# A change to a kernel

A Trainium2 kernel in raw Bass. Each change is traced through the code before it is run; then its result is given, and at the end why.

## The inputs

From the reference program:

~~~python
D_MODEL = 1024
BATCH = 1
SEQ = 256
DEPTH = 2
MEM_LEN = 256
HEAD_DIM = 64
ROPE_THETA = 10000.0
NORM_EPS = 1e-6
BLOCK = 128
SWA_HEADS = 8
SWA_KV_HEADS = 2
SWA_WINDOW = 128
MLA_HEADS = 8
MLA_Q_RANK = 384
MLA_KV_RANK = 256
MLA_NOPE_DIM = 64
MLA_ROPE_DIM = 32
MLA_V_DIM = 64
A_Q = SWA_HEADS * HEAD_DIM
A_KV = SWA_KV_HEADS * HEAD_DIM
EVEN_IN = A_Q + 2 * A_KV + MLA_Q_RANK + MLA_KV_RANK + MLA_ROPE_DIM
EVEN_SPLITS = [A_Q, A_Q + A_KV, A_Q + 2 * A_KV, A_Q + 2 * A_KV + MLA_Q_RANK,
               A_Q + 2 * A_KV + MLA_Q_RANK + MLA_KV_RANK]
EVEN_OUT = SWA_HEADS * HEAD_DIM + MLA_HEADS * MLA_V_DIM
DIL_HEADS = D_MODEL // HEAD_DIM
DIL_PATTERNS = ((128, 1), (512, 4), (2048, 16))
X_HEADS = 4
X_HEAD_DIM = 128
FFN_HIDDEN = -(-8 * D_MODEL // (3 * 256)) * 256
GRID_W = 64
CTX_LEN = 256
EPS = 1e-6
POOL_WINDOWS = (2, 4, 8, 16)
POOL_GROUPS = 4
POOL_GROUP_DIM = D_MODEL // 16
POOL_WIDTH = POOL_GROUPS * POOL_GROUP_DIM
SGU_CHUNK = 128
SGU_HEADS = 4
NA_KH = 8
def setup_inputs(seed=0):
    out = dict(first_inputs(seed))
    for name, value in second_inputs(seed + 1).items():
        if name != "x":
            out[name + "_2"] = value
    return out
def setup_inputs(seed=0):
    import zlib
    import numpy as np
    out = dict(_drawn_inputs(seed))
    spreads = {}
    factors = {'l0_mix_norm': 8.0,
     'l0_sinks': 7.463,
     'l0_q_norm': 8.0,
     'l0_kv_norm': 8.0,
     'l0_x_norm': 8.0,
     'l0_mem_norm': 8.0,
     'l0_ffn_norm': 6.231,
     'l1_mix_norm': 8.0,
     'l1_x_norm': 8.0,
     'l1_mem_norm': 8.0,
     'l1_ffn_norm': 6.571,
     'ctx_2': 21.48,
     'pool_scale_2': 2.708,
     'na_rpb_2': 7.528,
     'c_ctx_2': 8.0}
    for name, (base, spread) in spreads.items():
        noise = np.random.default_rng([zlib.crc32(name.encode()), seed]).standard_normal(out[name].shape)
        drawn = base * np.exp(spread * noise) if base else spread * noise
        out[name] = jnp.asarray(drawn.astype(out[name].dtype))
    for name, factor in factors.items():
        out[name] = (out[name] * factor).astype(out[name].dtype)
    return out
~~~

## The kernel

This version passes the check below. Parts that the changes do not touch are left out, as marked.

~~~python
from contextlib import ExitStack
import numpy as np
import concourse.bass as bass
from concourse import mybir
F32 = mybir.dt.float32
F32R = mybir.dt.float32r
I32 = mybir.dt.int32
ACT = mybir.ActivationFunctionType
ALU = mybir.AluOpType
AX = mybir.AxisListType
P = 128
D = 1024
KD = D // P
S = 256
NB = S // P
NEG = -1.0e30
# ... lines 17 to 20 left out
BANK = 512
SLOT = 2048
RING, PIECE, NFULL = 2 * SLOT, 1024, 8
NSPLIT = 2
# ... lines 25 to 31 stand in the diff
NCONST = _at
NFIRST = CONST_COLS["rot64"][0]
VEC_A = [("l0_mix_norm", 8), ("l0_x_norm", 8), ("l0_mem_norm", 8), ("l0_ffn_norm", 8),
# ... lines 35 to 41 left out
        at = base
# ... lines 43 to 47 left out
def constants():
    c = np.zeros((P, NCONST), np.float32)
    def put(name, a):
        lo, hi = CONST_COLS[name]
        c[:, lo:hi] = a
    put("ident", np.eye(P))
    put("ones", 1.0)
# ... lines 55 to 61 stand in the diff
    for j in range(16):
# ... lines 63 to 73 stand in the diff
    put("window", np.tile(np.where(inside, 0.0, NEG), (2, 4)))
    t = np.arange(S)
    inv = (np.float32(10000.0) ** (-np.arange(16, dtype=np.float32) / np.float32(16))).astype(np.float32)
    row_a = (t // 64).astype(np.float32)[:, None] * inv
    col_a = (t % 64).astype(np.float32)[:, None] * inv
# ... lines 79 to 87 stand in the diff
    put("freq_mla", f)
    spread = np.zeros((P, 4, P))
    for g in range(4):
        spread[32 * g, g] = 1.0
    put("spread", spread.reshape(P, 4 * P))
    return c
def masks():
# ... lines 95 to 98 left out
    n = np.zeros((S, S))
    for window, dil in ((128, 1), (512, 4), (2048, 16)):
        n += (d >= 0) & (d % dil == 0) & (d <= window // dil * dil)
    dil = np.where(n > 0, np.log(np.maximum(n, 1.0)), NEG)
    m = np.stack([causal, swa, dil]).reshape(3, NB, P, S).transpose(2, 0, 1, 3)
    return np.ascontiguousarray(m.reshape(P, 3 * BANK)).astype(np.float32)
def pool_matrices():
    t = np.arange(S)
    a = np.zeros((4, S, S))
    for g, w in enumerate((2, 4, 8, 16)):
        lo, hi = np.clip(t - w // 2, 0, S), np.clip(t + w - w // 2, 0, S)
# ... lines 110 to 113 left out
def build(nc, A, out):
    vcol = vec_columns()
    ctx = ExitStack()
    with ctx:
        def sb(name, shape, dt=F32):
            return ctx.enter_context(nc.sbuf_tensor(name, shape, dt))
        def sem(name):
            return ctx.enter_context(nc.semaphore(name))
# ... lines 122 to 124 left out
        RAW = sb("raw", [P, RING])
# ... lines 126 to 129 left out
        MASK = sb("mask", [P, 3 * BANK])
        CST = sb("cst", [P, NCONST])
        ROPE = sb("rope", [P, 4, S])
        SM = sb("scores", [P, 4, BANK])
        RSTD = sb("rstd", [P, 2 * S])
        PT = sb("probs_t", [P, 2, 2, BANK])
# ... lines 136 to 145 left out
        PST = ctx.enter_context(nc.psum_tensor("pst", [P, BANK], F32))
# ... lines 147 to 152 left out
        def const(name, rows=P):
            lo, hi = CONST_COLS[name]
            return CST[0:rows, lo:hi]
        ident, ones = const("ident"), const("ones")
        row_of_two = [bass.AP(tensor=ident.tensor, offset=ident.offset + e, ap=[[ident.ap[0][0], 2], [0, 64]])
                      for e in range(2)]
        def view(t, base, shape, p0=0, p1=P):
            n = 1
            for x in t.shape[1:]:
                n *= x
            dims, step = [], 1
            for k in reversed(shape):
                dims.insert(0, [step, k])
                step *= k
# ... lines 167 to 172 stand in the diff
            def __init__(self, high, low):
                self.high, self.low = high, low
            def tokens(self, lo, hi):
                return Pair(self.high[:, :, lo:hi], self.low[:, :, lo:hi])
            def tiles(self, lo, hi):
                return Pair(self.high[:, lo:hi, :], self.low[:, lo:hi, :])
# ... lines 179 to 188 left out
        def hr(base, tiles, T):
            return Pair(view(HR, base, (tiles, T)), view(HR, 4096 + base, (tiles, T)))
# ... lines 191 to 244 left out
        def part(src, base, n, at=0):
# ... lines 246 to 361 left out
        pieces, raw_at, landed, after, arrivals = {}, {}, {}, {}, []
# ... lines 363 to 383 left out
        def two_blocks(q, k, mask, v, dst, dv, h, sink=None, past=False):
            lo = 64 * (h % 2) if dv == 64 else 0
# ... lines 386 to 396 left out
        causal, swa, dil = (MASK[:, BANK * i:BANK * (i + 1)] for i in range(3))
# ... lines 398 to 431 left out
        def prob_slots(tasks):
            wide = [MASK[:, 0:BANK], MASK[:, BANK:2 * BANK]] if tasks[0]["nq"] == 1 else []
# ... lines 434 to 444 left out
        cols_full = sem("cols_full")
        cols_free = sem("cols_free")
# ... lines 447 to 452 stand in the diff
        sq_done = sem("sq_done")
        root_done = sem("root_done")
# ... lines 455 to 458 left out
        stored = sem("stored")
# ... lines 460 to 462 left out
        rot_done = sem("rot_done")
# ... lines 464 to 488 left out
        rotated = {}
# ... lines 490 to 495 left out
        def banks(m, T):
            per = BANK // T
            return [list(range(i, min(i + per, m))) for i in range(0, m, per)]
        def arrive(eng):
            eng.drain().then_inc(phase, 1)
        def join(eng, state):
            state["phase"] += 4
            eng.wait_ge(phase, state["phase"])
# ... lines 504 to 512 left out
        sin64, cos64, sin_mla, cos_mla = (table(lambda i: ROPE[:, i, :], i) for i in range(4))
        sin_axial, cos_axial = table(const, "sin_axial"), table(const, "cos_axial")
        swa_raw = [q_t(4, S)[:, 2 * i:2 * i + 2, :] for i in range(2)] + [swa_k]
        mla_raw = [mq[0:96, 2 * i:2 * i + 2, :] for i in range(4)] + [kr]
        dil_raw = [t(8, S)[:, 2 * i:2 * i + 2, :] for t in (q_t, k_t) for i in range(4)]
        na_raw = lambda T: [t(4, n)[:, 2 * i:2 * i + 2, 0:S] for t, n in ((q_t, T), (k_t, 2 * S)) for i in range(2)]
# ... lines 519 to 536 left out
        def _(pe):
# ... lines 538 to 554 left out
            def bank():
                g = st["acc"]
                st["acc"] += 1
                if g >= 4:
                    pe.wait_ge(acc_free[g % 4], g // 4)
                return PSACC[g % 4]
            def need(n):
                if n > waited[0]:
                    pe.wait_ge(stored, n)
# ... lines 564 to 571 left out
            def arriving(groups, ready):
                kt = len(groups[0][0][1])
                for k in range(kt):
                    need(ready(k))
                    for outs in groups:
# ... lines 577 to 581 left out
                        if k == kt - 1:
                            ins.then_inc(acc_full, 1)
# ... lines 584 to 586 left out
            def side_by_side(n, src, kt=KD, ready=None):
                for i in range(n):
                    wh, wl = grid(take(kt, 2 * P), kt, 2 * P)
                    tiles = ([bank(), bank()],) if ready is not None and i == 0 else ([None], [None])
                    for n_group, group in enumerate(tiles):
                        if group[0] is None:
                            group[0] = bank()
                        for k in range(kt):
# ... lines 595 to 598 left out
                            for j, b in enumerate(group):
# ... lines 600 to 605 left out
                                else:
                                    mm(b[:, 0:S], wl[:, k, c], high, start=False, stop=False)
                                    ins = mm(out, wh[:, k, c], two, start=False, stop=k == kt - 1)
                                    if k == kt - 1:
                                        ins.then_inc(acc_full, 1)
                    used()
            def groups_of(groups, ready):
                if ready is None:
                    for g in groups:
                        for dst, triples in g(bank()):
                            ins = product(dst, triples)
                        ins.then_inc(acc_full, 1)
                else:
                    arriving([g(bank()) for g in groups], ready)
            def turned(w, cols, src, kt, T, M=P, ready=None):
                wh, wl = w
                def group(m):
                    return lambda b: [
                        (b[0:M, T * j:T * j + T],
                         [((wh[:, k, cols[i]:cols[i] + M], wl[:, k, cols[i]:cols[i] + M]),
                           (src.high[:, k, 0:T], src.low[:, k, 0:T])) for k in range(kt)])
                        for j, i in enumerate(m)]
                groups_of([group(m) for m in banks(len(cols), T)], ready)
# ... lines 629 to 702 left out
            def mean_square(sq, nt, T, busy=0):
# ... lines 704 to 712 left out
                ins.then_inc(acc_full, 1)
            def spread(T, at=0, dst=PST, to=None, column=False):
                w, sel = T // 4, const("spread")
                to = at if to is None else to
                st["spread"] += 1
                pe.wait_ge(root_done, st["spread"])
# ... lines 719 to 721 left out
                if column:
                    for j in range(4):
                        lo = w * (j % 2)
# ... lines 725 to 730 left out
            def copied(g):
                pe.wait_ge(acc_free[g % 4], g // 4 + 1)
            def rotate(raw, rot, name, g):
                copied(g)
                for r in raw:
                    rotated.setdefault(name, []).append(st["acc"])
                    st["rope"] += 1
                    b = bank()
                    p0, n = r.start_partition(), r.shape[0]
                    for j in range(r.shape[1]):
                        ins = mm(b[p0:p0 + n, S * j:S * j + S], rot[p0:p0 + n, p0:p0 + n], r[:, j, :],
                                 start=True, stop=True)
                    ins.then_inc(acc_full, 1)
            def attention(tasks, mods=0, lead=None, tail=None, keys=None, ropes=None, late=None, busy={}):
# ... lines 745 to 768 left out
                def output(j):
# ... lines 770 to 774 left out
                    for n in range(kb):
                        for e in range(2):
                            t = tasks[2 * j + e]
                            lo, dv, c = t["at"]
                            v, at, w, to = t["sums"][n]
# ... lines 780 to 785 left out
                pe.wait_ge(rope_done, turned_by if ropes is None else ropes)
# ... lines 787 to 793 left out
                for j in range(pairs + 2):
# ... lines 795 to 797 left out
                    if j + 1 < pairs:
                        keep_busy(busy.get((j, "scores"), 0), PSO)
                        if j == 0:
                            copied(have - 1)
                            pe.wait_ge(rope_done, turned_by)
                        if j + 1 == late:
                            pe.wait_ge(rope_done, st["rope"])
# ... lines 805 to 824 left out
            def heads_product(stores):
# ... lines 826 to 836 left out
                def rest():
                    part(3, KD).then_inc(acc_full, 1)
# ... lines 839 to 861 left out
            def last_product(src, step):
# ... lines 863 to 880 left out
                ins.then_inc(acc_full, 1)
# ... lines 882 to 890 left out
            def turn_in(src):
                for j in range(4):
# ... lines 893 to 897 left out
                    ins.then_inc(acc_full, 1)
# ... lines 899 to 908 left out
            nc.tensor.transpose(b[:, 128:244], raw_vec[0:116, 1, :], ident[0:116, 0:116]).then_inc(acc_full, 1)
# ... lines 910 to 913 left out
            for l in range(2):
                ready = one_by_one() if l else by_tile(S)
                st["store"] += 4
                if l == 0:
# ... lines 918 to 932 left out
                    product(b[0:96, S:2 * S], [((wh[:, k, 64:160], wl[:, k, 64:160]),
                                                (AT[:, 0, k, 0:S], AT[:, 1, k, 0:S])) for k in range(KD)])\
                        .then_inc(acc_full, 1)
# ... lines 936 to 947 left out
                    ins.then_inc(acc_full, 1)
# ... lines 949 to 962 left out
                    def mla_lead():
# ... lines 964 to 967 left out
                        for t in range(NB):
                            c = slice(P * t, P * t + P)
                            b = bank()
                            product(b[:].rearrange("p (h d) -> p h d", h=8),
                                    [((ckvn.high[:, k, c], ckvn.low[:, k, c]), (heads(wh, k), heads(wl, k)))
                                     for k in range(2)]).then_inc(acc_full, 1)
                        used()
                    st["store"] += 1
                    attention(swa_tasks + mla_tasks, MODS, lead=mla_lead, tail=heads_product, late=SWA_H // 2,
                              keys=st["acc"] - 3, busy={(1, "scores"): 9, (2, "turn"): 7})
                else:
                    out = []
                    for i in range(10):
# ... lines 981 to 985 left out
                        if i == 0:
                            mean_square(sq1, KD, S)
# ... lines 988 to 994 stand in the diff
                side_by_side(3, ot)
                project(1, at_pair.tokens(S, 2 * S))
                mean_square(sq1, KD, S)
                project(1, at_pair.tokens(S, 2 * S))
                spread(S)
                values(1, blocks=(2, 3))
                project(2, at_pair, ready=by_tile(S))
                attention(x_tasks, lead=lambda: values(1, blocks=(2, 3)), keys=st["acc"] - 2, busy={(2, "turn"): 15})
# ... lines 1003 to 1020 left out
                        st["store"] += tiles // 2
# ... lines 1022 to 1032 left out
            for l in range(2):
                T = 2 * S if l == 0 else S
                blocks = list(range(T // P))
                if l == 0:
# ... lines 1037 to 1048 left out
                    ins.then_inc(acc_full, 1)
# ... lines 1050 to 1062 left out
                ins.then_inc(acc_full, 1)
# ... lines 1064 to 1071 left out
                for s in range(T // S):
# ... lines 1073 to 1079 left out
                    ins.then_inc(acc_full, 1)
                if l:
                    spread(S, at=S)
                for s in range(T // S):
                    g0 = st["acc"] - T // S
                    pe.wait_ge(acc_free[g0 % 4], g0 // 4 + 1)
# ... lines 1086 to 1088 left out
                    ins.then_inc(acc_full, 1)
                pe.wait_ge(ln_done, 4 if l == 0 else 6)
                for s in range(T // S):
# ... lines 1092 to 1100 left out
                    ins.then_inc(acc_full, 1)
                st["store"] += 2 * (T // S) + (4 if l else 0)
                for i in range(5):
                    if l and i == 2:
                        need(st["store"])
                    if i < 4:
                        project(1, at_pair, T if i < 2 else 2 * S)
# ... lines 1108 to 1121 stand in the diff
                pe.wait_ge(cols_free, st["pair"])
                for src, kt in ((pot(T), 2), (sot(T), 2), (ot_na(T), 4)):
                    for m in range(KD):
# ... lines 1125 to 1129 left out
                        else:
                            w = take(8, P)
                            turned(grid(w, 8, P), [0], at_pair, KD, T)
                        turned(grid(w, kt, P, base=8 * P), [0], src, kt, T)
# ... lines 1134 to 1149 left out
                pe.wait_ge(max_done, st["task"])
# ... lines 1151 to 1165 left out
                        st["store"] += tiles * T // BANK
# ... lines 1167 to 1181 left out
                                turn_out(m - 1, st["acc"] - 3)
                        if last:
                            turn_out(3, st["acc"] - 1)
# ... lines 1185 to 1191 stand in the diff
            def skew():
                pool.wait_ge(o_full, st["task"])
                nc.gpsimd.memset(lines, 0.0).then_inc(pad_zero, 1)
# ... lines 1195 to 1199 left out
                for i in range(16):
                    pool.wait_ge(w_low, split_pieces[ffn_split[0] + 2 * i - 1])
                    l, j = i // 8, i % 8
# ... lines 1203 to 1210 stand in the diff
            def attention(tasks, lead=None):
                slots, first = prob_slots(tasks), st["task"]
                for n, t in enumerate(tasks):
# ... lines 1214 to 1217 left out
                    nc.gpsimd.tensor_scalar(p, p, STAT[:, n % len(slots), 6:7], None, ALU.mult).then_inc(p_done, 1)
                st["task"] += len(tasks)
            def bias(l):
# ... lines 1221 to 1229 left out
                win = const("window")
                for i in range(NB * NA_H):
                    pool.wait_ge(w_low, split_pieces[bias_split[l] + i])
                    row = BIAS[:, i // NA_H, i % NA_H, :]
                    nc.gpsimd.tensor_tensor(row, row, win, ALU.add).then_inc(bias_done, 1)
            pool.wait_ge(sin_done, 1)
            rope(swa_raw, cos64, "swa")
# ... lines 1237 to 1243 stand in the diff
            for l in range(2):
                if l:
# ... lines 1246 to 1257 stand in the diff
                    (first_in, A["vec_a"], raw_vec[0:117, 0, :]), (first_in, A["vec_b"], raw_vec[0:116, 1, :]),
                    (first_in, A["consts"][:, P:NFIRST], CST[:, P:NFIRST]),
                    (const_in, bass.AP(tensor=A["positions"].tensor, offset=0, ap=[[0, P], [1, S]]),
# ... lines 1261 to 1263 left out
            def bank():
                g = st["acc"]
                st["acc"] += 1
                act.wait_ge(acc_full, g + 1)
                return PSACC[g % 4], acc_free[g % 4]
# ... lines 1269 to 1274 left out
            def split(n=1):
                for _ in range(n):
                    s = st["split"]
                    if s >= len(split_ids):
                        return
                    st["split"] += 1
                    u = split_ids[s]
                    if s >= NSPLIT:
                        act.wait_ge(*split_free[s - NSPLIT])
                    for n in range(len(pieces[u])):
                        split_piece(s, n)
            def copy_out(dst, src=lambda b: b[:, 0:BANK], scale=1.0):
                b, free = bank()
                nc.scalar.activation(dst, src(b), ACT.Copy, scale=scale).then_inc(free, 1)
            def second_halves(dst):
# ... lines 1290 to 1295 stand in the diff
            def squares(src, sq, nt, T, res=False):
                nc.scalar.activation(SCRATCH[:, st["roots"] % 11:st["roots"] % 11 + 1], EPSC[:], ACT.Sqrt)
                st["roots"] += 1
                for k in range(nt):
                    if res:
                        g = st["res"][k * len(st["res"]) // nt]
                        act.wait_ge(acc_free[g % 4], g // 4 + 1)
                    nc.scalar.activation(sq[:, k, 0:T], src[:, k, 0:T], ACT.Square).then_inc(sq_done, 1)
            def residual_squares(units, sq, T, gain=None):
                nc.scalar.activation(SCRATCH[:, st["roots"] % 11:st["roots"] % 11 + 1], EPSC[:], ACT.Sqrt)
                st["roots"] += 1
                n = 8
                for u in range(units):
                    if u < units - 1:
                        split()
                    for i in range(n * u // units, n * (u + 1) // units):
                        g = st["acc"] + i
                        act.wait_ge(acc_free[g % 4], g // 4 + 1)
# ... lines 1314 to 1317 left out
            def half_squares(s, g, k0):
                act.wait_ge(acc_free[g % 4], g // 4 + 1)
                for k in (k0, k0 + 1):
                    nc.scalar.activation(sq_half[s][:, k, :], XC[:, k, S * s:S * s + S], ACT.Square).then_inc(sq_done, 1)
            def gained_highs(units, gain, n=4):
                nc.scalar.activation(SCRATCH[:, st["roots"] % 11:st["roots"] % 11 + 1], EPSC[:], ACT.Sqrt)
                st["roots"] += 1
                for u in range(units):
                    if u < units - 1:
                        split()
                    for i in range(n * u // units, n * (u + 1) // units):
                        g = st["acc"] + i
                        act.wait_ge(acc_free[g % 4], g // 4 + 1)
# ... lines 1331 to 1372 left out
            def attention(tasks, mods=0, lead=None):
# ... lines 1374 to 1389 left out
                def probs(n):
# ... lines 1391 to 1396 left out
                    nc.scalar.activation(PT[:, j % 2, n % 2, 0:w], b[:, 0:w], ACT.Copy).then_inc(t_copied, 1)
# ... lines 1398 to 1455 left out
            for l in range(2):
# ... lines 1457 to 1512 left out
                else:
                    g = st["acc"]
# ... lines 1515 to 1526 stand in the diff
                        for t in range(NB):
                            ins = nc.scalar.activation(v_dil[:, t, S * i:S * i + S], b[:, S * t:S * t + S], ACT.Copy,
# ... lines 1529 to 1535 stand in the diff
                residual(1)
                split()
# ... lines 1538 to 1560 left out
                for kind, c in ffn_turns:
                    tiles = FFN_CHUNKS[c][1]
                    if kind == "in":
                        for m in range(0, tiles, 2):
# ... lines 1565 to 1573 left out
                            act.wait_ge(stored, st["store"] - 1)
# ... lines 1575 to 1604 left out
            for l in range(2):
# ... lines 1606 to 1630 left out
                for s in range(T // S):
                    g = st["acc"]
                    st["acc"] += 1
                    highs([pot(T).tokens(S * s, S * s + S)], ready=(acc_free[g % 4], g // 4 + 1))
                if l:
                    shifted_highs(1, 0, S, mem_chunks()[0:2], 1, 0)
                for s in range(T // S):
                    g = st["acc"]
                    st["acc"] += 1
                    highs([sot(T).tokens(S * s, S * s + S)], ready=(acc_free[g % 4], g // 4 + 1))
                if l:
                    shifted_highs(1, 0, S, mem_chunks()[2:4], 1, 4)
                for i in range(2):
# ... lines 1644 to 1660 stand in the diff
                    for m in range(KD):
                        b, free = bank()
                        i = st["sig"]
                        if b3 or m >= 2:
                            g = st["acc"] - 1 - 3
                            act.wait_ge(acc_free[g % 4], g // 4 + 1)
# ... lines 1667 to 1678 left out
                for kind, c in ffn2_turns(T):
                    if kind == "in":
                        for m in range(0, tiles, 2):
# ... lines 1682 to 1687 left out
                            for n in banks(2, T) if l == 0 else ():
                                b, free = bank()
                                g, i = st["acc"] - 1, st["sig"]
                                if m or c or n[0]:
                                    act.wait_ge(stored, st["store"])
# ... lines 1693 to 1697 left out
                    else:
                        if l and (kind, c) == ffn2_turns(T)[-1]:
# ... lines 1700 to 1712 left out
                            for j in range(2):
# ... lines 1714 to 1716 left out
                                act.dma_start(out[0, P:2 * P, BANK * j:BANK * j + BANK], y).then_inc(out_sem, 16)
# ... lines 1718 to 1745 left out
                                split()
            act.wait_ge(out_sem, 32)
            assert st["split"] == len(split_ids)
# ... lines 1749 to 1755 stand in the diff
            BIG = 3.0e38
            def link(ins):
                st["chain"] += 1
                ins.then_inc(chain["dve"], 1)
                dve.wait_ge(chain["dve"], st["chain"])
            def bank():
                g = st["acc"]
                st["acc"] += 1
                dve.wait_ge(acc_full, g + 1)
                return PSACC[g % 4], acc_free[g % 4]
            def own(free):
                dve.wait_ge(free, (st["acc"] - 1) // 4 + 1)
            def split_piece(s, n):
# ... lines 1769 to 1772 left out
                r, c = raw_at[u, n], slice(w0, w0 + nw)
# ... lines 1774 to 1776 left out
            def split(n=1):
                for _ in range(n):
                    s = st["split"]
                    if s >= len(split_ids):
                        return
                    st["split"] += 1
                    for n in range(len(pieces[split_ids[s]])):
                        split_piece(s, n)
            def tmp_like(i, d):
                return view(PT, BANK * (2 + i % 2), tuple(d.shape[1:]))
            def low():
# ... lines 1788 to 1796 left out
                ins.then_inc(stored, 1)
            def room():
# ... lines 1799 to 1802 left out
                if i >= 2:
                    dve.wait_ge(stored, i - 1)
# ... lines 1805 to 1808 left out
            def inverted(T, at=0):
                g = st["acc"]
                st["acc"] += 1
                dve.wait_ge(acc_free[g % 4], g // 4 + 1)
                w = T // 4
                V.reciprocal(RSTD[:, at:at + w], RSTD[:, at:at + w]).then_inc(root_done, 1)
            def spreaded():
                st["spread"] += 1
                dve.wait_ge(spread_done, st["spread"])
# ... lines 1818 to 1884 left out
            def gained_low(m, gain):
                for k in m:
                    st["store"] += 1
                    dve.wait_ge(high_done, st["store"])
                    V.scalar_tensor_tensor(at_pair.low[:, k, 0:S], XC[:, k, 0:S], VEC[:, gain + k:gain + k + 1],
                                           at_pair.high[:, k, 0:S].bitcast(F32), ALU.mult, ALU.subtract)\
                        .then_inc(stored, 1)
# ... lines 1892 to 1896 left out
            def times_row(dst, g, scale=1.0):
                dve.wait_ge(acc_full, g + 1)
                V.scalar_tensor_tensor(dst, PSACC[g % 4][:].rearrange("p (a n) -> p a n", a=2), scale, RROW2, ALU.mult,
                                       ALU.mult).then_inc(acc_free[g % 4], 1)
# ... lines 1901 to 1911 left out
            def merged_low(T, k):
# ... lines 1913 to 1915 left out
                V.tensor_tensor(d.low[:, k, 0:T], y_t(T)[:, k, :], d.high[:, k, 0:T].bitcast(F32), ALU.subtract)\
                    .then_inc(stored, 1)
            def modulation(upto):
                while st["mod"] < upto:
# ... lines 1920 to 1926 left out
                    V.tensor_reduce(new, parts, AX.X, ALU.add).then_inc(cols_free, 1)
# ... lines 1928 to 1931 left out
            def late_op():
# ... lines 1933 to 1941 left out
                else:
                    dve.wait_ge(mod_added, st["added"] - vectors(q) + 1)
# ... lines 1944 to 1947 left out
            def late_known(upto):
                while st["known"] < upto:
# ... lines 1950 to 1953 left out
                    for s in range(vectors(q)):
                        cols = PSS[1][:, S * s:S * s + S].rearrange("p (c j r) -> p j c r", c=2, r=32)[:, :, :, 0]
                        ins = V.tensor_tensor(MODC[:, m:m + KD, s].rearrange("p (j c) -> p j c", c=2), cols,
                                              VEC[:, bm:bm + KD].rearrange("p (j c) -> p j c", c=2), ALU.add)
                    ins.then_inc(mod_known, 1)
                    dve.wait_ge(mod_known, q + 1)
            def turned(ins):
                st["turned"] += 1
                ins.then_inc(rope_done, 1)
                dve.wait_ge(rope_done, st["turned"])
            def key_turned():
                b, free = bank()
                V.tensor_tensor(kr_turned[:, 0, :], b[64:96, 0:S], sin_mla(kr)[:, 0, :], ALU.mult).then_inc(free, 1)
                st["rot"] += 1
                own(free)
            def key_spread():
# ... lines 1970 to 1975 stand in the diff
                    b, free = bank()
                    p0, n = r.start_partition(), r.shape[0]
                    m = r.shape[1]
                    rot = b[p0:p0 + n, 0:S * m].rearrange("p (a n) -> p a n", a=m)
                    tmp = TMP[p0:p0 + n, 0, 0:S * m].rearrange("p (a n) -> p a n", a=m)
                    V.tensor_tensor(tmp, rot, sinv(r), ALU.mult).then_inc(free, 1)
                    st["rot"] += 1
                    dve.wait_ge(rot_done, st["rot"])
                    own(free)
                    turned(V.tensor_tensor(r, r, tmp, ALU.add))
            def final_tiles(u):
# ... lines 1987 to 1989 left out
                for t in (1, 0):
                    if t == 0:
                        dve.wait_ge(fin_sq, 2 * u + 1)
                    c = slice(S * u, S * u + S)
                    V.tensor_tensor(out_nat[:, t, c], OUT_T[t][u // 2][:, S * (u % 2):S * (u % 2) + S], out_gain[:, c],
                                    ALU.mult).then_inc(fin_y, 1)
            def first_halves(dst):
                for j in range(2):
                    b, free = bank()
                    st["relu"] += 1
                    dve.wait_ge(relu_done, st["relu"])
                    half = dst[:, S * j:S * j + S]
                    V.tensor_tensor(half, half, b[:, 0:S], ALU.add).then_inc(free, 1)
# ... lines 2003 to 2039 left out
            def attention(tasks, mods=0, lead=None, both=False, between=()):
# ... lines 2041 to 2066 left out
                def inverse(n):
# ... lines 2068 to 2075 left out
                    if both:
                        p = slots[n % len(slots)][:, 0:S]
                        V.tensor_scalar(p, p, stat[:, 6:7], None, ALU.mult).then_inc(p_done, 1)
                    p, c = slots[n % len(slots)][:, S:2 * S], 5 + t["nq"]
                    V.tensor_scalar(p, p, stat[:, c:c + 1], None, ALU.mult).then_inc(p_done_dve, 1)
                def output(n):
                    d = tasks[n]["dst"]
                    if d is not None:
                        dve.wait_ge(high_done, st["store"] + 1)
                        st["store"] += 1
                        V.tensor_tensor(d.low[:, 0, :], out_bank(first, lots[n])[:, 0:S],
                                        d.high[:, 0, :].bitcast(F32), ALU.subtract).then_inc(stored, 1)
# ... lines 2088 to 2116 left out
            def angle(i):
# ... lines 2118 to 2121 left out
                ang = ROPE[:, i, :]
# ... lines 2123 to 2134 left out
            for k in range(KD):
                g = st["acc"] + k // 2
                dve.wait_ge(acc_free[g % 4], g // 4 + 1)
                V.tensor_tensor(sq_x[:, k, :], XC[:, k, 0:S], XC[:, k, 0:S], ALU.mult).then_inc(sq_done, 1)
            st["acc"] += 5
            for l in range(2):
                if l == 0:
# ... lines 2142 to 2178 left out
                    attention(swa_tasks + mla_tasks, MODS,
                              lead=lambda: rope(mla_raw[0:4], sin_mla),
                              between=(key_turned, key_spread))
                    st["acc"] += 2
                else:
# ... lines 2184 to 2190 left out
                    times_row(dil_raw[0], g, 64 ** -0.5)
                    for i in range(1, 10):
                        if i < 8:
                            times_row(dil_raw[i], st["acc"], 64 ** -0.5 if i < 4 else 1.0)
# ... lines 2195 to 2201 stand in the diff
                    st["acc"] += 2
                for m in banks(8, S):
                    if m[0]:
# ... lines 2205 to 2215 left out
                for m in banks(8, S):
# ... lines 2217 to 2223 left out
                for kind, c in ffn_turns:
                    tiles = FFN_CHUNKS[c][1]
                    if kind == "in":
                        for m in range(0, tiles, 2):
# ... lines 2228 to 2235 left out
                            V.tensor_tensor(gate, gate, RROW2, ALU.mult).then_inc(gate_scaled, 1)
# ... lines 2237 to 2243 left out
                            V.tensor_tensor(up, raw_gate, up, ALU.mult).then_inc(val_done, 1)
# ... lines 2245 to 2248 left out
                    else:
# ... lines 2250 to 2256 left out
                        raw = l == 0 and (kind, c) == ffn_turns[-1]
# ... lines 2258 to 2274 left out
            for l in range(2):
# ... lines 2276 to 2283 left out
                else:
# ... lines 2285 to 2288 left out
                    dve.wait_ge(acc_free[g % 4], g // 4 + 1)
# ... lines 2290 to 2295 left out
                for b in range(nb):
                    V.tensor_scalar(vs[:, b, :], vs[:, b, :], BN[:, b, 6:7], BN[:, b, 8:9], ALU.subtract,
                                    ALU.mult).then_inc(ln_done, 1)
# ... lines 2299 to 2312 left out
                for s in range(T // S):
# ... lines 2314 to 2317 left out
                    V.tensor_scalar(t[:, 1, :], b[:, S:2 * S], VEC[:, ps + 1:ps + 2], None, ALU.mult).then_inc(free, 1)
# ... lines 2319 to 2322 left out
                for s in range(T // S):
                    b, free = bank()
                    i = room()
                    c = slice(S * s, S * s + S)
                    V.tensor_tensor(TMP[:, i % 2, :].rearrange("p (a n) -> p a n", a=2),
                                    b[:, 0:BANK].rearrange("p (a n) -> p a n", a=2),
                                    u_t(T)[:, :, c], ALU.mult).then_inc(free, 1)
# ... lines 2330 to 2333 left out
                for i in range(5):
                    if i < 4:
# ... lines 2336 to 2342 stand in the diff
                mod_gain(l, 1)
                for b3 in range(3):
                    for m in range(KD):
                        g = st["acc"]
                        st["acc"] += 1
                        dve.wait_ge(acc_free[g % 4], g // 4 + 1)
# ... lines 2349 to 2352 left out
                        tmp = TMP[:, m % 2, 0:T]
# ... lines 2354 to 2357 left out
                        V.tensor_tensor(tmp if b3 else y, SM[:, i % 2, 0:T], b[:, 0:T], ALU.mult).then_inc(free, 1)
# ... lines 2359 to 2381 left out
                for kind, c in ffn2_turns(T):
                    if kind == "in":
                        for m in range(0, tiles, 2):
# ... lines 2385 to 2393 left out
                            for n in banks(2, T) if l == 0 else ():
                                b, free = bank()
                                st["relu"] += 1
                                dve.wait_ge(relu_done, st["relu"])
# ... lines 2398 to 2445 left out
            V.tensor_reduce(RCOL, STAT[:, 0:2, 0:4], AX.X, ALU.add).then_inc(fin_root, 1)
# ... lines 2447 to 2449 left out
            for j in range(2):
# ... lines 2451 to 2453 left out
                V.tensor_scalar(y, y, RCOL[:, 0:1], None, ALU.mult).then_inc(fin_half, 1)
            assert st["split"] == len(split_ids)
        @block.sync
        def _(sp):
            def rows(name):
                return A[name][0].rearrange("(b p) d -> p b d", p=P)
            def small_tables(l):
# ... lines 2461 to 2463 left out
                for g in range(4):
                    lo = 64 * (g % 2)
                    sp.dma_start(wpool[lo:lo + 64, g // 2, lo:lo + 64], A["w_pool_2"][l, g]).then_inc(b2_in, 16)
# ... lines 2467 to 2520 left out
~~~

## The check

Each version is built for the chip and then run in the instruction-level simulator with its race detector on. The run must end, and the outputs must be finite and agree with the reference within bounds. A version can fail by a data race, a semaphore race, a deadlock, NaN or inf, wrong values, a read of memory that it has not written, or a refusal by the build. The simulator fills memory that was never written with NaN and refuses most reads of bytes that still belong to an earlier tile.

## Change 1, to the kernel above

~~~diff
--- before.py
+++ after.py
@@ -25,7 +25,7 @@
 CONST_COLS = {}
 _at = 0
 for _name, _width in (("ident", 128), ("ones", 128), ("spread", 512), ("rot64", 128), ("rot_mla", 128),
-                      ("rot_axial", 128), ("window", 256), ("cos_axial", 256), ("sin_axial", 256), ("freq64", 1),
+                      ("window", 256), ("cos_axial", 256), ("sin_axial", 256), ("freq64", 1),
                       ("freq_mla", 1)):
     CONST_COLS[_name] = (_at, _at + _width)
     _at += _width
@@ -55,7 +55,7 @@
     rot64 = np.zeros((P, P))
     for h in range(2):
         for j in range(32):
-            rot64[h * 64 + j, h * 64 + 32 + j] = -1.0
+            rot64[h * 64 + j, h * 64 + 32 + j] = 1.0
             rot64[h * 64 + 32 + j, h * 64 + j] = 1.0
     put("rot64", rot64.T)
     rot_mla = np.zeros((P, P))
@@ -63,11 +63,6 @@
         rot_mla[64 + j, 80 + j] = -1.0
         rot_mla[80 + j, 64 + j] = 1.0
     put("rot_mla", rot_mla.T)
-    rot_axial = np.zeros((P, P))
-    for j in range(64):
-        rot_axial[2 * j, 2 * j + 1] = -1.0
-        rot_axial[2 * j + 1, 2 * j] = 1.0
-    put("rot_axial", rot_axial.T)
     col = np.arange(64)
     start = np.clip(col - 8, 0, 48)
     inside = (col[None, :] >= start[:, None]) & (col[None, :] < start[:, None] + 16)
@@ -79,9 +74,9 @@
     ang = np.concatenate([row_a, col_a], axis=1).T
     ang = np.tile(np.repeat(ang, 2, axis=0), (2, 1))
     put("cos_axial", np.cos(ang))
-    put("sin_axial", np.sin(ang))
+    put("sin_axial", np.sin(ang) * np.tile([-1.0, 1.0], P // 2)[:, None])
     inv32 = (np.float32(10000.0) ** (-np.arange(0, 64, 2, dtype=np.float32) / np.float32(64))).astype(np.float32)
-    put("freq64", np.tile(inv32, 4)[:, None])
+    put("freq64", np.concatenate([-inv32, inv32, -inv32, inv32])[:, None])
     inv16 = (np.float32(10000.0) ** (-np.arange(0, 32, 2, dtype=np.float32) / np.float32(32))).astype(np.float32)
     f = np.zeros((P, 1))
     f[64:96, 0] = np.tile(inv16, 2)
@@ -167,6 +162,7 @@
             assert base + step <= n
             return bass.AP(tensor=t[:].tensor, offset=p0 * n + base, ap=[[n, p1 - p0]] + dims)
         TMP = view(PT, 2 * BANK, (2, BANK))
+        OTHER = [view(PT, BANK * i, (2, S)) for i in range(2)]
         def wk(base, *shape, **kw):
             return view(WK, base, shape, **kw)
         class Pair:
@@ -447,6 +443,7 @@
         acc_full = sem("acc_full")
         acc_free = [sem(f"acc_free{i}") for i in range(4)]
         rope_done = sem("rope_done")
+        exchanged = [sem(f"exchanged{i}") for i in range(2)]
         bias_done = sem("bias_done")
         phase = sem("phase")
         chain = {e: sem("chain_" + e) for e in ("act", "dve", "pool")}
@@ -988,7 +985,7 @@
                         elif i == 1:
                             spread(S, column=True)
                         else:
-                            rotate(dil_raw[i - 2:i - 1], const("rot64"), "dil", out[i - 2])
+                            st["rope"] += 1
                     values(1)
                     attention(dil_tasks, MODS, lead=lambda: values(1), tail=heads_product, busy={(1, "scores"): 5, (1, "second"): 6})
                 pe.wait_ge(cols_free, st["pair"])
@@ -1108,14 +1105,13 @@
                     else:
                         values(1, blocks=[0, 1, 2, 3])
                     if i:
-                        rotate(na_raw(T)[i - 1:i], const("rot_axial"), f"na{l}",
-                               st["acc"] - 1 - (len(banks(2, T)) if i < 2 else 2))
+                        st["rope"] += 1
                 gates = []
                 def gate_tail(stores):
                     gates.append(take(8, P))
                     turned(grid(gates[0], 8, P), [0], at_pair, KD, T)
                 attention(na_tasks(l), 0 if l else MODS, lead=lambda: values(1, blocks=[0, 1, 2, 3]), tail=gate_tail,
-                          keys=st["acc"] - 3, ropes=st["rope"] - 1)
+                          keys=st["acc"] - 2, ropes=st["rope"] - 1)
                 if l == 0:
                     bias_split.append(st["split"] + 1)
                 need(st["store"] - (8 if l == 0 else 4))
@@ -1185,7 +1181,7 @@
             assert st["unit"] == len(order)
         @block.gpsimd
         def _(pool):
-            st = {"phase": 0, "rot": 0, "task": 0, "acc": 0}
+            st = {"phase": 0, "rot": 0, "task": 0, "acc": 0, "swaps": 0}
             go = lambda: fence(pool, st)
             nc.gpsimd.memset(EPSC[:], EPS).then_inc(pad_zero, 1)
             nc.gpsimd.memset(SILC[:], 0.0).then_inc(pad_zero, 1)
@@ -1203,8 +1199,13 @@
                     src = bass.AP(tensor=WK[:].tensor, offset=127 * l, ap=[[6400, 120], [0, 8], [1, 127]])
                     pool.dma_start(SKEW[l][:, 8 * j:8 * j + 8, :], src).then_inc(skew_w, 16)
             def rope(raw, cosv, name):
-                for g, r in zip(rotated[name], raw):
-                    pool.wait_ge(acc_full, g + 1)
+                for g, r in zip(rotated[name] if name else raw, raw):
+                    if name:
+                        pool.wait_ge(acc_full, g + 1)
+                    else:
+                        n = st["swaps"]
+                        st["swaps"] += 1
+                        pool.wait_ge(exchanged[n % 2], 64 * (n // 2 + 1))
                     nc.gpsimd.tensor_tensor(r, r, cosv(r), ALU.mult).then_inc(rot_done, 1)
                     st["rot"] += 1
                     pool.wait_ge(rot_done, st["rot"])
@@ -1237,7 +1238,7 @@
             attention(swa_tasks + mla_tasks, lead=lambda: rope(mla_raw, cos_mla, "mla"))
             st["task"] += X_H
             skew()
-            rope(dil_raw, cos64, "dil")
+            rope(dil_raw, cos64, None)
             attention(dil_tasks)
             st["task"] += X_H
             pool.wait_ge(o_full, st["task"])
@@ -1246,12 +1247,12 @@
                     pool.wait_ge(max_done, st["task"])
                 nc.gpsimd.memset(wpool, 0.0).then_inc(pad_zero, 1)
                 bias(l)
-                rope(na_raw(2 * S if l == 0 else S), cos_axial, f"na{l}")
+                rope(na_raw(2 * S if l == 0 else S), cos_axial, None)
                 attention(na_tasks(l))
         @block.scalar
         def _(act):
             st = {"phase": 0, "chain": 0, "acc": 0, "task": 0, "sig": 0, "split": 0, "store": 0, "res": [], "lot": 0,
-                  "pair": 0, "roots": 0, "steps": 0}
+                  "pair": 0, "roots": 0, "swaps": 0, "steps": 0}
             go = lambda: fence(act, st)
             for done, src, dst in (
                     (ident_in, A["consts"][:, 0:P], CST[:, 0:P]),
@@ -1290,6 +1291,18 @@
                 for j in range(2):
                     b, free = bank()
                     nc.scalar.activation(dst[:, S * j:S * j + S], b[:, S:2 * S], ACT.Copy).then_inc(relu_done, 1)
+            def exchange(raw, g, blocks):
+                n = st["swaps"]
+                st["swaps"] += 1
+                act.wait_ge(acc_free[g % 4], g // 4 + 1)
+                if n > 1:
+                    act.wait_ge(rope_done, 8 + n - 1)
+                dst = OTHER[n % 2]
+                for lo in range(4):
+                    to = slice(32 * lo, 32 * lo + 32) if blocks else slice(64 * (lo // 2) + lo % 2, 64 * (lo // 2) + 64, 2)
+                    at = 32 * (lo ^ 1) if blocks else 64 * (lo // 2) + (lo % 2 ^ 1)
+                    of = slice(at, at + 32) if blocks else slice(at, 64 * (lo // 2) + 64, 2)
+                    act.dma_start(dst[to], raw[of]).then_inc(exchanged[n % 2], 16)
             def residual(n):
                 st["res"] = list(range(st["acc"], st["acc"] + n))
                 st["acc"] += n
@@ -1515,12 +1528,18 @@
                     st["acc"] += 1
                     split()
                     root(KD, S)
-                    split(3)
+                    split()
+                    exchange(dil_raw[0], g, True)
+                    for i in range(1, 3):
+                        split()
+                        exchange(dil_raw[i], g + 1 + i, True)
                     for i in range(4):
                         highs(mem_chunks()[i:i + 1])
                         split()
-                    split()
-                    st["acc"] += 13
+                        exchange(dil_raw[3 + i], g + 4 + i, True)
+                    split()
+                    exchange(dil_raw[7], g + 8, True)
+                    st["acc"] += 7
                     act.wait_ge(acc_free[g % 4], g // 4 + 1)
                     def v_lead(i):
                         b, free = bank()
@@ -1529,7 +1548,6 @@
                                                        scale=RCOL[:, t:t + 1])
                         ins.then_inc(free, 1)
                         split()
-                        st["acc"] += i < 2
                     for i in range(3):
                         v_lead(i)
                     attention(dil_tasks, MODS, lead=lambda: v_lead(3))
@@ -1644,17 +1662,16 @@
                     for m in banks(2, T):
                         copy_out(q_t(4, T)[:, 2 * i + m[0]:2 * i + m[-1] + 1, :], shape(len(m)), 64 ** -0.5)
                     split()
-                    st["acc"] += i
+                    exchange(na_raw(T)[i], st["acc"] - 1, False)
                 for i in range(2):
                     for m in range(2):
                         copy_out(k_t(4, 2 * S)[:, 2 * i + m, :])
                     split()
-                    st["acc"] += 1
+                    exchange(na_raw(T)[2 + i], st["acc"] - 1, False)
                 def na_lead(i):
                     for j in range(2):
                         copy_out(v_na[:, 2 * j:2 * j + 2, S * i:S * i + S], shape2)
                     split()
-                    st["acc"] += i == 0
                 na_lead(0)
                 attention(na_tasks(l), 0 if l else MODS, lead=lambda: na_lead(1))
                 for b3 in range(3):
@@ -1749,7 +1766,7 @@
         @block.vector
         def _(dve):
             st = {"phase": 0, "chain": 0, "acc": 0, "task": 0, "rot": 0, "sig": 0, "split": 0, "store": 0, "mod": 0,
-                  "relu": 0, "turned": 0, "spread": 0, "added": 0, "known": 0}
+                  "relu": 0, "turned": 0, "spread": 0, "added": 0, "known": 0, "swaps": 0}
             go = lambda: fence(dve, st)
             V = nc.vector
             pending = []
@@ -1970,6 +1987,16 @@
                 rep = lambda a: bass.AP(tensor=a.tensor, offset=a.offset, ap=[list(a.ap[0]), [0, MLA_H], [1, S]])
                 dve.wait_ge(rot_done, st["rot"])
                 turned(V.tensor_tensor(mk[64:96, :, :], rep(kr), rep(kr_turned[:, 0, :]), ALU.add))
+            def rope_exchanged(r, sinv):
+                n = st["swaps"]
+                st["swaps"] += 1
+                dve.wait_ge(stored, st["store"])
+                tmp = TMP[:, 0, :].rearrange("p (a n) -> p a n", a=2)
+                dve.wait_ge(exchanged[n % 2], 64 * (n // 2 + 1))
+                link(V.tensor_tensor(tmp, OTHER[n % 2], sinv(r), ALU.mult))
+                st["rot"] += 1
+                dve.wait_ge(rot_done, st["rot"])
+                turned(V.tensor_tensor(r, r, tmp, ALU.add))
             def rope(raw, sinv):
                 dve.wait_ge(stored, st["store"])
                 for i, r in enumerate(raw):
@@ -2195,7 +2222,7 @@
                         st["acc"] += 1
                         split()
                         if i > 1:
-                            rope(dil_raw[i - 2:i - 1], sin64)
+                            rope_exchanged(dil_raw[i - 2], sin64)
                         if 2 <= i < 6:
                             memory(1, i - 2, i - 1)
                     attention(dil_tasks, MODS)
@@ -2336,7 +2363,7 @@
                         split()
                     st["acc"] += len(banks(2, T)) if i < 2 else 2
                     if i:
-                        rope(na_raw(T)[i - 1:i], sin_axial)
+                        rope_exchanged(na_raw(T)[i - 1], sin_axial)
                 st["acc"] += 2
                 dve.wait_ge(bias_done, NB * NA_H * (l + 1))
                 attention(na_tasks(l), 0 if l else MODS)
~~~

### Trace

1. Hunks in order.
- Constants: `rot_axial` goes (NCONST falls by 128); `rot64` gets +1 twice; `sin_axial` and `freq64` take signs.
- `OTHER`: two [P,2,S] views on PT columns 0..511 and 512..1023.
- Semaphores `exchanged[0..1]`.
- PE: the dil and axial `rotate` calls become `st["rope"] += 1`; `keys` goes from acc-3 to acc-2.
- Pool: `rope` with name None waits on `exchanged`.
- ACT: `exchange` issues four DMAs per swap; the `st["acc"]` skips shrink; the dil splits are spread out.
- DVE: `rope_exchanged` replaces `rope` for dil and axial.

2. Constants. NFIRST is the start of `rot64`, after ident, ones and spread, so it stays 768. Old rotation: row 64h+j gets -x[64h+32+j], row 64h+32+j gets +x[64h+j]. Now both signs are +, and `np.concatenate([-inv32, inv32, -inv32, inv32])` gives 128 rows whose sine is negative exactly on rows 0..31 and 64..95. Cosine is even. SWA still uses `rot64` on PE together with sin64, so it gets the same product. MLA keeps `rot_mla` and `freq_mla`. Axial: row 2j wants -x[2j+1], and the tile [-1,1] puts the minus on even rows. The signs agree. One open point is whether the range reduction in `angle` takes negative angles; its lines are left out.

3. DMA geometry. Blocks: lo=0 writes rows 0..31 from 32..63; lo=1 writes 32..63 from 0..31; lo=2 writes 64..95 from 96..127; lo=3 the reverse. Axial: lo=0 writes 0,2..62 from 1,3..63; lo=1 writes 1,3..63 from 0,2..62; lo=2 and 3 do the same at 64. Each DMA moves 32 partitions by [2,256], and the four cover all 128 rows of OTHER. The partition step of 2 rows sits in dim 0. The Trainium skill demands a one-row step from compute engines and warns DMAs only about steps in later dims, so its text does not forbid this. The DVE add and multiply operands all cover partitions 0..127, so no quadrant mismatch arises. OTHER is F32, so an F32 source needs no cast on the ACT queue.

4. Dil bank numbers. PE makes p0=g, mean square g+1, p1=g+2, ..., p7=g+8. ACT calls `exchange(dil_raw[i], g + 1 + i)` for i=1,2, which is g+2 and g+3; `g + 4 + i` for raw 3..6 is g+4..g+7; raw 7 uses g+8. Each wait `acc_free[g % 4] >= g//4+1` is met by DVE's `times_row` for that raw. ACT's counter: old +13 was seven projections plus six rotations; now +7, so `v_lead(0)` lands on g+9, assuming the left-out `root` counts one bank. The `i < 2` increments matched the last two rotations and leave with them. DVE adds 1 per trip, and its `bank()` in `rope` is gone. The counts agree.

5. Axial banks. At l=0, T=512: q0 two banks, q1 two, k0 two, k1 two, values two, values two. ACT takes them through `copy_out` without skips; DVE adds 2 for each. At l=1, T=256, each q takes one bank, and DVE adds `len(banks(2, T))` = 1. `keys=st["acc"] - 2` is now the first values bank, where acc-3 was that bank when a rotation followed the values; `copied(have - 1)` names the second values bank. It holds.

6. Does `exchange` see both q copies at l=0? It waits only on acc_free of the second bank. Both copies run on ACT; the skill calls ACT's queue strict FIFO. The increment belongs to the second ACTIVATE, and completion follows that order on an in-order pipeline, so the pair is taken as finished. This rests on ordered completion, a small residual doubt.

7. Semaphore values. Swap n adds 64 to `exchanged[n % 2]`; DVE and Pool wait for `64 * (n // 2 + 1)`: n=0 64, n=1 64, n=7 256, n=15 512. Could swap n+2 feed the wait of swap n? `act.wait_ge(rope_done, 8 + n - 1)` comes first. rope_done counts SWA 3, MLA 4, key 1 = 8, then one per swap, so swap n-2 gives 8+n-1. For n=2 it is 9, after swap 0; for n=8 it is 15, after swap 6; n=15 needs 22, after swap 13. DVE's `turned` follows its `exchanged` wait and its rot_done wait on Pool's product, so both waiters are past. The full 64 also means every engine share has landed.

8. Data hazards on r and OTHER. r is written by DVE (dil) or ACT (axial), read by the DMA after acc_free, multiplied in place by Pool after `exchanged`, then added by DVE after rot_done. DVE reads OTHER under the same wait, and `link` closes its write to tmp before the add. TMP starts at column 1024, apart from OTHER, and is reused only after `turned` has waited for the add.

9. Is PT columns 0..1023 free when OTHER is used? `PT[:, j % 2, n % 2]` puts even pairs there. Before swap 0 the last known reader is an earlier attention on PE; the acc_free wait goes through DVE's acc_full and a later PE product, which follows those reads. Afterwards, dil attention waits for `turned_by`, all eight swaps. For axial, `ropes=st["rope"] - 1` lets pair 0 scores start before the last swap (n=11, OTHER[1]). PE waits `rope_done, turned_by` at j==0 before scores of pair 1; the pair 0 transposes are in left-out lines, apparently after that, and ACT writes PT only from them. Other unseen PT users cannot be checked.

10. Deadlock on dil? ACT does split, root, split, exchange 0. That waits on times_row 0, which needs PE's spread after p1, then ACT's root and DVE's reciprocal: all earlier in ACT order. Exchange 2 waits for rope 0, at DVE trip i=2; DVE needs exchange 0, times_row 1 and 2, and its splits. ACT has made four splits by then, the same total as `split(3)` plus one. DVE trip 2 then runs `memory(1, 0, 1)`, which follows rope 0 and so can wait for `highs` of chunk 0. Middle trip: exchange 4 needs rope 2 (trip i=4), behind memory chunk 1, whose highs ACT issues before exchange 4. Last: exchange 7 needs rope 5 (trip i=7) and times_row 7; ACT has made nine splits. No circle appears in the printed lines.

11. Deadlock on axial? Exchange 8 and 9 need rope_done 15 and 16, already met. Exchange 10, after k0, needs rope 8. Pool multiplies r only after `bias(l)`, whose `w_low` waits need DVE splits. DVE has done the trips i=0 and i=1 splits before rope 8, and ACT three by exchange 10. Exchange 11 needs rope 9 at DVE trip 2. Pool does not wait for anything ACT issues after the blocked exchange. PE counts `st["rope"]` by one per swap, as DVE does. Closed as far as printed.

12. Forecast: no printed line fails. The riskiest new access is the DMA into OTHER; `act.wait_ge(rope_done, 8 + n - 1)` closes its reuse, and PE's rope_done wait closes it against the probabilities. Left open are `angle` with negative frequencies, hidden PT users and the build's view of the step-2 partition slices. A pass is likeliest, with wrong values or a race next.

Verdict before the run: it passes the check (chance of passing: 75 in 100).

### Result

The version passed the check. It also gave the right result on a Trainium2 chip.

## Why change 1 passed

A near version failed with a semaphore race:

~~~text
SemaphoreRace: Pool (I-13458) waits for semaphore $129 exchanged >= 64, which can be met by Activation (I-14539) (incremented it to 16), Activation (I-14540) (incremented it to 32), Activation (I-14541) (incremented it to 48), Activation (I-14542) (incremented it to 64) and also by Activation (I-14549) (incremented it to 80), Activation (I-14550) (incremented it to 96), Activation (I-14551) (incremented it to 112), Activation (I-14552) (incremented it to 128): on hardware the wait may pass after either.
~~~

From that version to this one:

~~~diff
--- before.py
+++ after.py
@@ -444,5 +444,5 @@
         acc_free = [sem(f"acc_free{i}") for i in range(4)]
         rope_done = sem("rope_done")
-        exchanged = sem("exchanged")
+        exchanged = [sem(f"exchanged{i}") for i in range(2)]
         bias_done = sem("bias_done")
         phase = sem("phase")
@@ -1204,6 +1204,7 @@
                         pool.wait_ge(acc_full, g + 1)
                     else:
+                        n = st["swaps"]
                         st["swaps"] += 1
-                        pool.wait_ge(exchanged, 64 * st["swaps"])
+                        pool.wait_ge(exchanged[n % 2], 64 * (n // 2 + 1))
                     nc.gpsimd.tensor_tensor(r, r, cosv(r), ALU.mult).then_inc(rot_done, 1)
                     st["rot"] += 1
@@ -1302,5 +1303,5 @@
                     at = 32 * (lo ^ 1) if blocks else 64 * (lo // 2) + (lo % 2 ^ 1)
                     of = slice(at, at + 32) if blocks else slice(at, 64 * (lo // 2) + 64, 2)
-                    act.dma_start(dst[to], raw[of]).then_inc(exchanged, 16)
+                    act.dma_start(dst[to], raw[of]).then_inc(exchanged[n % 2], 16)
             def residual(n):
                 st["res"] = list(range(st["acc"], st["acc"] + n))
@@ -1992,5 +1993,5 @@
                 dve.wait_ge(stored, st["store"])
                 tmp = TMP[:, 0, :].rearrange("p (a n) -> p a n", a=2)
-                dve.wait_ge(exchanged, 64 * (n + 1))
+                dve.wait_ge(exchanged[n % 2], 64 * (n // 2 + 1))
                 link(V.tensor_tensor(tmp, OTHER[n % 2], sinv(r), ALU.mult))
                 st["rot"] += 1
~~~

The easiest place to break was the completion count of the exchange DMAs. Each swap issues four `act.dma_start(dst[to], raw[of])`, and two swaps can be in flight, because `act.wait_ge(rope_done, 8 + n - 1)` holds swap n only until swap n-2 has been added.

In the near version all swaps raised one `exchanged`. The message shows Pool's wait for 64 open to four increments (16 to 64) and to four later ones (80 to 128): likely swap 0 and swap 1. The deciding rule is on the Trainium skill's DMA page: when DMAs in flight share a semaphore, a later one's early engine completions can fill an earlier one's count, so each in-flight slot needs its own. Pool could then multiply `r` before the swap's rows had been read, and DVE could read an incomplete `OTHER`.

Here the increment goes to `exchanged[n % 2]`, and both readers wait for `64 * (n // 2 + 1)`. Swaps n and n+1 use different semaphores. Swap n+2 shares swap n's, but its `rope_done` wait needs swap n's final add, which follows DVE's `exchanged` wait and, through `dve.wait_ge(rot_done, st["rot"])`, Pool's. No later increment can therefore meet an earlier wait. The same wait protects `OTHER[n % 2]` from being overwritten while DVE reads it.

The trace in hindsight. Step 7 decided it: it asked whether swap n+2 could feed swap n's wait and closed that with the `rope_done` wait, with correct values (9 for n=2, 15 for n=8, 22 for n=15). It did not spell out that swaps n and n+1 overlap, which is why there are two semaphores. Steps 4, 9, 10 and 11 rested partly on left-out lines: the bank taken by `root`, hidden PT users, the splits behind `w_low`. The simulator pass and the correct chip result settle, for these inputs, the doubts about `angle` with negative frequencies and about the build accepting the partition step of two; step 6's ordering doubt drew no report.

To carry over. When engine work is replaced by DMAs with two transfers in flight, give each buffer slot its own completion semaphore, and check that the wait before reusing a slot comes after every waiter on that slot's earlier count or, as far as the count alone goes, after the increments which that waiter counted.
